# A change to a kernel

A Trainium2 kernel in raw Bass. Each change is traced through the code before it is run; then its result is given, and at the end why.

## The inputs

From the reference program:

~~~python
D_MODEL = 1024
BATCH = 1
SEQ = 256
DEPTH = 1
POOL_WIDTH = D_MODEL // 2
POOL_WINDOWS = (2, 4, 8, 16)
POOL_GROUPS = len(POOL_WINDOWS)
POOL_GC = POOL_WIDTH // POOL_GROUPS
HEAD_DIM = 64
ATTN_HEADS = (D_MODEL // 2) // HEAD_DIM
ATTN_WIDTH = ATTN_HEADS * HEAD_DIM
MOBA_BLOCK = 256
MOBA_TOPK = 3
QUERY_CHUNK = 64
ROPE_THETA = 500000.0
ROT_DIM = HEAD_DIM // 4
N_BRANCH = 2
IN_WIDTH = 2 * POOL_WIDTH + 4 * ATTN_WIDTH + N_BRANCH * D_MODEL
EPS = 1e-6
D_MIX = D_MODEL
RET_HEADS = 4
RET_DK = 128
RET_DV = 128
RET_CHUNK = 128
NSA_HEADS = 8
NSA_KV_GROUPS = 2
NSA_HPG = NSA_HEADS // NSA_KV_GROUPS
NSA_DH = 64
CMP_LEN = 32
CMP_STRIDE = 16
CMP_HID = 256
SEL_BLOCK = 64
SEL_TOPN = 16
WINDOW = 512
Q_BLOCK = 128
FORCED_SCORE = 1e9
ROPE_THETA_2 = 10000.0
PEER_HEADS = 8
PEER_NKEYS = 128
PEER_EXPERTS = PEER_NKEYS * PEER_NKEYS
PEER_TOPK = 16
PEER_DQ = 256
PEER_DHALF = PEER_DQ // 2
PEER_TOK_BLOCK = 128
NORM_EPS = 1e-6
KV_COLS = NSA_KV_GROUPS * NSA_DH
def setup_inputs(seed=0):
    out = dict(first_inputs(seed))
    for name, value in second_inputs(seed + 1).items():
        if name != "x":
            out[name + "_2"] = value
    return out
def setup_inputs(seed=0):
    import zlib
    import numpy as np
    out = dict(_drawn_inputs(seed))
    spreads = {}
    factors = {'b_ada': 8.0,
     'g_norm': 5.375,
     'pool_scale': 4.367,
     'b_ada_2': 3.038,
     'g_norm_mix_2': 7.641,
     'pe_cmp_k_2': 8.0,
     'pe_cmp_v_2': 7.079,
     'w_cmp_k1_2': 3.254,
     'b_cmp_k1_2': 8.0,
     'w_cmp_k2_2': 3.15,
     'b_cmp_v1_2': 40.959,
     'g_norm_ffn_2': 6.717,
     'g_norm_final_2': 7.839}
    for name, (base, spread) in spreads.items():
        noise = np.random.default_rng([zlib.crc32(name.encode()), seed]).standard_normal(out[name].shape)
        drawn = base * np.exp(spread * noise) if base else spread * noise
        out[name] = __import__('jax').numpy.asarray(drawn.astype(out[name].dtype))
    for name, factor in factors.items():
        out[name] = (out[name] * factor).astype(out[name].dtype)
    return out
~~~

## The kernel

This version passes the check below. Parts that the changes do not touch are left out, as marked.

~~~python
from contextlib import ExitStack
import numpy as np
import concourse.bass as bass
from concourse import mybir
F32 = mybir.dt.float32
F32R = mybir.dt.float32r
U32 = mybir.dt.uint32
ALU = mybir.AluOpType
ACT = mybir.ActivationFunctionType
AX = mybir.AxisListType.X
P = 128
T = 256
NT = T // P
D = 1024
C = D // P
EPS = 1e-6
ROOT_D = 32.0
PANEL = C * 512
SLOTS = 4
H = 8
NEG = -1e30
LOWEST = -3e38
NCMP = 15
# ... lines 24 to 29 stand in the diff
REP = P // FEW
NB = TD // BATCH
J0 = 44
STAGE = 8
ROW_BUFFERS = 6
TAKE = 8
SUM_COLUMN = [8 + 7 * k // 4 for k in range(FEW)]
EARLY_ROW = [100 + 2 * k for k in range(ROW_BUFFERS)]
ROW_COLUMN = [SUM_COLUMN[k] + 1 for k in range(FEW - ROW_BUFFERS)]
TAKE_COLUMN = [1 + k // 2 for k in range(TAKE)]
TAKE_COLUMN += [SUM_COLUMN[TAKE * (k // TAKE - 1)] + 1 + k % TAKE for k in range(TAKE, FEW)]
FOLD_COLUMN = 122
LATE_ORDER = [(1, 0), (1, 1), (0, 0), (0, 1)]
TAIL_ROWS = [(0, 0, FEW, 0), (0, FEW, 0, 1), (1, 0, 0, 0), (1, FEW, FEW, 1)]
LAST_BATCH = P - 4
GATE_LOAD = [10 + 16 * k for k in range(4)]
GATE_SUM = [20 + 16 * k for k in range(4)]
GATE_ROW = [48, 80]
GATE_ADD = [54, 86]
UP_SPLIT = 4
GS_GROUP = 2
POOL_UP = []
DVE_UP = list(range(P))
BATCH_COLUMN = [J0 + (LAST_BATCH - J0) * m // (NB - 1) for m in range(NB)]
# ... lines 54 to 62 left out
STREAM += [("in2", 5, PANEL, "pe"), ("in2b", None, C * 280, "pe"), ("in2", 4, PANEL, "pe"),
# ... lines 64 to 80 left out
def ada_after(order, done):
    out = []
    while done[0] < len(ADA) and ADA[done[0]] < order:
        out.append(ADA[done[0]])
        done[0] += 1
    return out
def steps():
# ... lines 88 to 147 left out
    out.extend(("sum", last, c) for c in range(4, C))
# ... lines 149 to 166 left out
    both = lambda i: [("proj", "in2", i, t) for t in range(NT)]
# ... lines 168 to 237 left out
HIGH_AT = [("hT3", 0), ("G", 14336), ("G", 7168), ("hT3", 0), ("G", 14336), ("G", 7168), ("G", 12288)]
HIGH_AT += [(("hT3", 0), ("G", 14336), ("G", 2048))[k % 3] for k in range(13)]
HIGH_AT += [("ring", 1536), ("hT3", 0), ("G", 9216), ("ring", 1536)]
HIGH_AT += [("hT3", 0), ("G", 7168), ("ring", 1536), ("G", 12288)]
HIGH_AT += [("G", 2048), ("G", 7168), ("G", 12800), ("ring", 1536), ("G", 5120), ("ring", 5632)]
HIGH_AT += [("G", 2048), ("G", 7168), ("ring", 1536), ("hT3", 0), ("G", 7168), ("ring", 1536), ("hT3", 0), ("G", 7168)]
HIGH_AT += [("G", 2048), ("G", 5120), ("hT3", 0), ("ring", 5632)]
# ... lines 245 to 263 left out
        both = np.stack([np.cos(ang), np.sin(ang)], 1).astype(f)
# ... lines 265 to 292 left out
    pack = lambda xs: np.ascontiguousarray(np.concatenate([np.asarray(x, f) for _, x in xs], 1))
    offsets = {}
    for xs in (parts, keep):
        at = 0
        for name, x in xs:
            offsets[name] = (at, x.shape[1])
            at += x.shape[1]
    return pack(parts), pack(keep), np.ascontiguousarray(band.reshape(P, -1), dtype=f), offsets
def program(nc, d, out):
    offsets = d["offsets"]
    with ExitStack() as ctx:
        address = {}
        def sb(name, cols):
            address[name] = (nc.sbuf_base + 31) // 32 * 32
            return ctx.enter_context(nc.sbuf_tensor(name, [P, cols], F32))
        sem = lambda name: ctx.enter_context(nc.semaphore(name))
        G = sb("G", P * T)
        ring = sb("ring", (RAW + 2 * SPLIT) * D)
        x = sb("x", NT * D)
        hT3 = sb("hT3", C * T)
        rows = sb("rows", 3 * D)
        gateA, gfin, gateB = (rows[:, k * D:(k + 1) * D] for k in range(3))
        n_tab, n_keep = d["tab"].shape[1], d["keep"].shape[1]
# ... lines 316 to 321 stand in the diff
        gs_r = over("gs_r", "x", 0, 2 * GS_GROUP * (2 * TD + FEW))
        wq_high_r = over("wq_high_r", "G", TMP + 9216, 3 * HALF)
        wq_low_r = over("wq_low_r", "G", 0, TMP)
        places = {place: over(f"{place[0]}_{place[1]}_r", place[0], place[1] + (TMP if place[0] == "G" else 0), HALF)
                  for place in dict.fromkeys(HIGH_AT + SPLIT_ROWS)}
# ... lines 327 to 333 stand in the diff
            if len(dims) == 1:
                return v
            names = "abcd"[:len(dims)]
            sizes = {names[k]: dims[k] for k in range(1, len(dims))}
            return v.rearrange(f"p ({' '.join(names)}) -> p {' '.join(names)}", **sizes)
        def table(name, *dims):
            at, n = offsets[name]
            return view(keep if name in ("ident", "iota", "ones", "lane") else tab, at, *(dims or (n,)))
        slot = [view(G, k * PANEL, PANEL) for k in range(SLOTS)]
        tmp = lambda off, *dims: view(G, TMP + off, *dims)
        rtm = lambda off, *dims: view(ring, off, *dims)
        ident, ones = table("ident"), table("ones")
        rope1 = table("rope1", 2, NT, 8)
        ropeR = table("ropeR", 2, NT, 64)
        ropeN = table("ropeN", 2, NT, 32)
        decay = table("decay", 4, 3 * P)
        mask = table("mask")
        cmpadd, cmpok = table("cmpadd", NT, NCMP), table("cmpok", NT, NCMP)
        acc = [view(tab, n_tab + 512 * k, 512) for k in range(2)]
        gate2 = view(tab, offsets["decay"][0], D)
        xv = view(x, 0, NT, D)
        hT = [tmp(0, C, T), tmp(0, C, T), tmp(5120, C, T)]
        x0_high, x0_low = (view(places[p], 0, C, T) for p in SPLIT_ROWS[:2])
        x1_high, x1_low = (view(places[p], 0, C, T) for p in (("ring", 3584), ("G", 0)))
        up_high = [view(places["ring", 5632], 1024 * k, 4, T) for k in range(2)]
        up_rows_low = [view(places["G", 0], 1024 * k, 4, T) for k in range(2)]
        mT_high = [view(places[p], 0, C, T) for p in (("G", 5120), ("ring", 3584))]
        mT_low = [view(places[p], 0, C, T) for p in (("ring", 5632), ("G", 0))]
        xn = [tmp(12288, NT, D), tmp(9216, NT, D), tmp(9216, NT, D)]
        row = view(G, TMP + 2048, 512)[0:1, :]
# ... lines 364 to 371 left out
        pbuf = [rtm(384 * k, 384) for k in range(2)] + [rows[:, 0:384]]
# ... lines 373 to 380 left out
        kv_twice = view(hT3, 0, 4, NT, 2 * P)
# ... lines 382 to 394 left out
        def col(*dims):
            n = int(np.prod(dims))
            v = view(small, s_at[0], *dims)
# ... lines 398 to 416 left out
        s_all = tmp(4096, NT, 16, P)
        v16, i16u = tmp(8192, NT, 16, K16), tmp(8704, NT, 16, K16)
        cand = tmp(9728, H, K16, K16)
        eq = tmp(11776, H, K16, K16)
        tv = tmp(13824, H, K16)
        tju = tmp(13952, H, K16)
        taf = tmp(14208, 2, H, K16)
        sel3 = tmp(14464, 3, NT, P)
        sm8 = tmp(15232, H)
        stage = tmp(15360, 2, STAGE, FEW)
        row_buffer = [tmp(8192 + k * D, D) for k in range(ROW_BUFFERS)]
        few = tmp(14336, D)
        flat = view(tab, 6 * BATCH * P, P)
        row_id, z_id, row_w, row_z = (view(tab, 6 * BATCH * P + P + FEW * k, FEW) for k in range(4))
        O1 = [view(hot_r, 512 * k, BATCH, P) for k in range(2)]
        O2 = [view(hot_r, 1024 + 1024 * k, BATCH, 2, P) for k in range(2)]
        picks = view(x, D, 2, T)
        w_low = [view(x, 512 * k, BATCH, P) for k in range(2)]
        w_both = view(w_both_r, 0, 2, T)
        gate_half = view(tab, 0, 4, 512)
        gate_acc = [view(tab, 2048 + 512 * k, 512) for k in range(2)]
        gs = [view(gs_r, GS_GROUP * (2 * TD + FEW) * k, GS_GROUP, 2 * TD + FEW) for k in range(2)]
        raw = view(ring, 0, RAW, D)
# ... lines 440 to 445 stand in the diff
        z_few = nc.dram_tensor("z_few", (P, P, FEW), F32, kind="Internal").ap()
        z_cells = z_few.rearrange("i j (f o) -> (i j f) o", o=1)
        up_rows = d["up"].rearrange("j i d -> (j i) d")
        iota = table("iota")
        pair = [None] + [ctx.enter_context(nc.psum_tensor(f"banks{2 * b}", [P, 1024], F32)) for b in (1, 2)]
        ps = [ctx.enter_context(nc.psum_tensor(f"bank{b}", [P, 512], F32)) for b in (0, 1, 6, 7)]
        ps = ps[0:2] + [pair[1 + b // 2][:, (b % 2) * 512:(b % 2) * 512 + 512] for b in range(4)] + ps[2:4]
        wpair = [view(pair[1 + b], 0, BATCH, 2, P) for b in range(2)]
        row_sum = pair[1][:, :]
        full = [sem(f"bank{b}_full") for b in range(6)]
        freed = [sem(f"bank{b}_freed") for b in range(6)]
        panel_in = [[sem(f"panel_in{k}_{half}") for half in range(2)] for k in range(SLOTS)]
        first_in = sem("first_in")
        row_full, row_copied, row_cols, start_cols = sem("row_full"), sem("row_copied"), sem("row_cols"), sem("start_cols")
        squares = sem("squares")
        x_turned = sem("x_turned")
        x_added, xg_ready, squares_b = sem("x_added"), sem("xg_ready"), sem("squares_b")
        consts_in, tables_in, band_in = sem("consts_in"), sem("tables_in"), sem("band_in")
        gateA_in, w2_in = sem("gateA_in"), sem("w2_in")
        x_in, twice_ready = sem("x_in"), sem("twice_ready")
        acc_ready = sem("acc_ready")
        dve_chain = sem("dve_chain")
        var_ready, rstd_ready, xn_ready = sem("var_ready"), sem("rstd_ready"), sem("xn_ready")
        c2_exp, half_set = sem("c2_exp"), sem("half_set")
        mod_ready = sem("mod_ready")
        smax, sexp, snorm = sem("smax"), sem("sexp"), sem("snorm")
        pv_done = sem("pv_done")
        o_freed, ret_merged, stats_done = sem("o_freed"), sem("ret_merged"), sem("stats_done")
        y_ready, y_pool_ready = sem("y_ready"), sem("y_pool_ready")
        merged_ready = sem("merged_ready")
        x_ready, kc_cleared, ret_normed = sem("x_ready"), sem("kc_cleared"), sem("ret_normed")
        blk_ready, cmp_ready, cmpe, cmpp = sem("blk_ready"), sem("cmp_ready"), sem("cmpe"), sem("cmpp")
        ret_copied = sem("ret_copied")
        ret_p, ret_done, gn_var, gn_rstd = sem("ret_p"), sem("ret_done"), sem("gn_var"), sem("gn_rstd")
        sel_ready = sem("sel_ready")
        wexp, wexp_in = sem("wexp"), sem("wexp_in")
        selT_full = sem("selT_full")
        raw_in = [sem(f"raw_in{k}") for k in range(RAW)]
        high_ready, low_ready = sem("high_ready"), sem("low_ready")
        up_low_dve, up_low_pool = sem("up_low_dve"), sem("up_low_pool")
# ... lines 486 to 491 stand in the diff
        split_high, split_low, split_low_dve, split_part = (sem(f"split_{k}") for k in ("high", "low", "low_dve", "part"))
        up_high_ready, m_high_ready = sem("up_high_ready"), sem("m_high_ready")
        x1_high_ready, x1_low_ready = sem("x1_high_ready"), sem("x1_low_ready")
        h_high_ready, h_low_ready = sem("h_high_ready"), sem("h_low_ready")
        col_done, gelu_done = sem("col_done"), sem("gelu_done")
        picks_copied, w_added, w_low_copied = sem("picks_copied"), sem("w_added"), sem("w_low_copied")
        x_saved, x_reloaded = sem("x_saved"), sem("x_reloaded")
        hot_ready, w_full = sem("hot_ready"), sem("w_full")
        w_done, w_copied, z_done = sem("w_done"), sem("w_copied"), sem("z_done")
        gs_high, gs_low = sem("gs_high"), sem("gs_low")
        gate_in, gate_step, gate_full = sem("gate_in"), sem("gate_step"), sem("gate_full")
        sum_done, gated, y2_ready, squares2 = sem("sum_done"), sem("gated"), sem("y2_ready"), sem("squares2")
        out_ready, stored = sem("out_ready"), sem("stored")
        ring_free = sem("ring_free")
        def head_buffer(hh):
            return hh % 2 if hh < H else hh % 3
        def bank_to_fill(eng, s):
            b, _, before, _ = USE[s]
            if before:
                eng.wait_ge(freed[b], before)
            return ps[b]
        def bank_full(ins, s):
            ins.then_inc(full[USE[s][0]], 1)
# ... lines 515 to 550 left out
        def unit_views(k):
            n, half = UNITS[k]
            at = (n % SLOTS) * PANEL
            if STREAM[n][0] in ("poolup", "attnup"):
                cols = slice(half * 512, (half + 1) * 512)
                raw_half, low = (view(v, at, 4, D)[:, :, cols] for v in (G, wq_low_r))
                words = HALF
            else:
                words = STREAM[n][2] // 2
                raw_half, low = (view(v, at + half * words, 4, words // 4) for v in (G, wq_low_r))
            high = view(places[HIGH_AT[k]], 0, 4, words // 4)
# ... lines 562 to 576 left out
        def wq_half(h):
# ... lines 578 to 580 left out
            high = view(wq_high_r, ((h + 1) % 3) * HALF, HALF)
            return n, slot[n % SLOTS][:, part], high, view(wq_low_r, at, HALF)
        def with_weights(j):
            return BATCH * sum(column < j for column in KEEP_COLUMN)
        def late_columns(j):
            return sum(with_weights(k) > 0 for k in range(j + 1))
# ... lines 587 to 597 left out
        def _(sp):
# ... lines 599 to 625 left out
            for n in range(RAW, 2 * P):
# ... lines 627 to 632 left out
                if RAW + STAGE - 1 <= n < P + RAW and (n - RAW + 1) % STAGE == 0:
                    m = (n - RAW + 1) // STAGE - 1
                    sp.wait_ge(gelu_done, STAGE * (m + 1))
                    sp.dma_start(z_few[:, m * STAGE:(m + 1) * STAGE, :], stage[:, m % 2]).then_inc(z_stored[m % 2], 16)
# ... lines 637 to 644 left out
            sp.wait_ge(col_done, P + 64)
# ... lines 646 to 657 left out
        def _(pool):
# ... lines 659 to 699 left out
            def take(k):
                m = k // TAKE
                if k == 0:
                    for half in range(2):
                        pool.wait_ge(z_stored[half], 16 * (P // STAGE // 2))
# ... lines 705 to 728 left out
        def _(act):
# ... lines 730 to 734 left out
            for t in range(NT):
                nc.scalar.activation(xn[0][:, t, :], xv[:, t, :], ACT.Copy, scale=rstd[:, t:t + 1]).then_inc(xn_ready, 1)
            act.wait_ge(row_full, 1)
            nc.scalar.activation(row, ps[6][0:1, :], ACT.Copy).then_inc(row_copied, 1)
# ... lines 739 to 747 left out
            def x0_high_part(t, half):
                evacuated(act, ("xT", 0, t, half))
                c, tok = slice(4 * half, 4 * half + 4), slice(t * P, (t + 1) * P)
                nc.scalar.activation(x0_high[:, c, tok], hT[0][:, c, tok], ACT.Copy).then_inc(x0_high_ready, 1)
            def unit_high(k):
# ... lines 753 to 763 left out
                nc.scalar.activation(high, raw_half, ACT.Copy).then_inc(split_high, 1)
            def expert_high(n):
                act.wait_ge(raw_in[n % RAW], 16 * (n // RAW + 1))
                nc.scalar.activation(split_parts(n)[:, 0, :], raw[:, n % RAW, :], ACT.Copy).then_inc(high_ready, 1)
            def query_high(h):
# ... lines 769 to 775 left out
                nc.scalar.activation(high, raw_half, ACT.Copy).then_inc(wq_high, 1)
            for s in STEPS:
# ... lines 778 to 781 left out
                elif kind == "xT" and s[1] > 0:
# ... lines 783 to 786 left out
                    dst, ready = (x1_high, x1_high_ready) if b == 1 else (h_high, h_high_ready)
# ... lines 788 to 809 left out
                elif kind == "xout":
                    act.wait_ge(rstd_ready, 3)
                    for t in range(NT):
                        nc.scalar.activation(xv[:, t, :], xg[:, t, :], ACT.Copy, scale=r_pair[:, t, 0:1]).then_inc(x_ready, 1)
                elif kind == "twice":
                    k, which = s[1], (0, 1, 2, 4)[(2, 0, 1, 3)[s[1]]]
                    for t in range(NT):
# ... lines 817 to 819 left out
                        nc.scalar.activation(dst, src.unsqueeze(2).to_broadcast([P, 2, 2, 64]), ACT.Copy).then_inc(twice_ready, 1)
                elif kind == "proj":
# ... lines 822 to 824 left out
                    elif name == "in1" and i in (4, 0):
                        src = bank_read(act, s)
                        dst = v_nat if i == 4 else u_nat
                        bank_free(nc.scalar.activation(dst[:, t, :], src[:, :], ACT.Copy), s)
                    elif name == "in1" and i in (5, 1):
# ... lines 830 to 832 left out
                        bank_free(nc.scalar.activation(z[:, t, :], src[:, :], ACT.Copy, scale=0.5), s)
# ... lines 834 to 840 left out
                    elif name == "in2" and i == 2:
                        src = bank_read(act, s)
                        bank_free(nc.scalar.activation(v_nat[:, t, :], src[:, :], ACT.Copy), s)
                    elif name == "in2" and i == 3:
                        src = bank_read(act, s)
                        nc.scalar.activation(eza[:, t, :], src[:, :], ACT.Tanh, scale=0.5)
                        bank_free(nc.scalar.activation(za[:, t, :], src[:, :], ACT.Copy, scale=0.5), s)
                elif kind == "qkT" or kind == "rT":
                    src = bank_read(act, s)
                    dst = qkT[:, s[1], :, s[2] * P:(s[2] + 1) * P]
                    bank_free(nc.scalar.activation(dst, src[:, :].rearrange("p (c n) -> p c n", c=4), ACT.Copy), s)
                elif kind == "nqT":
                    src = bank_read(act, s)
                    dst = nqT[:, :, s[1] * P:(s[1] + 1) * P]
                    bank_free(nc.scalar.activation(dst, src[:, :].rearrange("p (c n) -> p c n", c=4), ACT.Copy), s)
                elif kind == "kvT":
                    src = bank_read(act, s)[:, :].rearrange("p (g n) -> p g n", g=2)
                    dst = kvT[:, s[1], :, :]
                    if s[1] < 2:
                        nc.scalar.activation(dst[0:64, :, :], src[0:64, :, :], ACT.Copy)
                        ins = nc.scalar.activation(dst[64:P, :, 0:T - 1], src[64:P, :, 1:T], ACT.Copy)
                    else:
                        ins = nc.scalar.activation(dst, src, ACT.Copy)
# ... lines 864 to 866 left out
                elif kind == "pT":
# ... lines 868 to 871 left out
                    bank_free(nc.scalar.activation(ptbuf[hh % 2], src[:, 0:384], ACT.Copy), s)
                elif kind == "poolT":
                    src = bank_read(act, s)
                    bank_free(nc.scalar.activation(dT[:, 2 * s[1]:2 * s[1] + 2, :],
                                                   src[:, :].rearrange("p (g n) -> p g n", g=2), ACT.Copy), s)
                elif kind in ("oT", "upT"):
                    src = bank_read(act, s)
                    dst = up_high[1 if kind == "oT" else 0][:, :, s[1] * P:(s[1] + 1) * P]
                    nc.scalar.activation(dst, src[:, :].rearrange("p (c n) -> p c n", c=4), ACT.Copy).then_inc(up_high_ready, 1)
                elif kind == "mT":
# ... lines 882 to 884 left out
                    nc.scalar.activation(dst, src[:, :].rearrange("p (c n) -> p c n", c=4), ACT.Copy).then_inc(m_high_ready, 1)
# ... lines 886 to 888 left out
                elif kind == "retC":
                    act.wait_ge(ret_done, 4)
                    for t in range(NT):
                        nc.scalar.activation(merged[1][:, t, 0:512], ps[4 + t][:, :], ACT.Copy).then_inc(ret_copied, 1)
                elif kind == "hid":
                    src = bank_read(act, s)[0:2 * NCMP, 0:2 * P].rearrange("p (c n) -> p c n", c=2)
                    bank_free(nc.scalar.activation(hid_nat[0:2 * NCMP, s[1]], src, ACT.Copy), s)
# ... lines 896 to 901 left out
                elif kind == "cmpK":
                    src = bank_read(act, s)
                    act.wait_ge(kc_cleared, 1)
                    for odd in range(2):
                        rows = slice(64 * odd, 64 * odd + 64)
                        ins = nc.scalar.activation(kcT[rows, :, odd, :],
                                                   src[rows, 0:30].rearrange("p (g n) -> p g n", g=2), ACT.Copy)
                    bank_free(ins, s)
                elif kind == "cmpV":
                    src = bank_read(act, s)
                    bank_free(nc.scalar.activation(vcomp[0:NCMP, :, :], src[0:NCMP, 0:128]
                                                   .rearrange("p (g e) -> p g e", g=2), ACT.Copy), s)
# ... lines 914 to 916 left out
                elif kind == "cmpT":
                    src = bank_read(act, s)
                    bank_free(nc.scalar.activation(pcT[:, s[1], :], src[:, 0:P], ACT.Copy), s)
                elif kind == "peerq":
                    if s[1] % 2 == 0 and s[1] < 6:
                        for h in (s[1] + 2, s[1] + 3):
                            query_high(h)
                    elif s[1] == 6:
                        for n in range(SPLIT):
                            expert_high(n)
                    src = bank_read(act, s)
                    bank_free(nc.scalar.activation(qpT[:, 2 * s[1]:2 * s[1] + 2, :],
                                                   src[:, :].rearrange("p (g n) -> p g n", g=2), ACT.Copy), s)
                elif kind == "peers":
                    src = bank_read(act, s)
                    t, part = divmod(s[1], 4)
                    bank_free(nc.scalar.activation(s_all[:, t, 4 * part:4 * part + 4, :],
                                                   src[:, :].rearrange("p (g n) -> p g n", g=4), ACT.Copy), s)
                if kind == "wout":
                    _, b, half, t = s
                    k, c = 4 * b + 2 * t + half, slice(half * 512, (half + 1) * 512)
                    act.wait_ge(x_added, k + 1)
                    ins = nc.scalar.activation(xn[1][:, t, c], xv[:, t, c], ACT.Square, accum_out=sqx[:, t, half:half + 1])
                    if b == 0:
                        act.wait_ge(xg_ready, k + 1)
                        ins = nc.scalar.activation(ps[4 + 2 * half + t][:, :], xg[:, t, c], ACT.Square, accum_out=sqg[:, t, half:half + 1])
                    ins.then_inc(squares_b, 1)
                if s == ("proj", "in2", 4, 1):
# ... lines 945 to 951 stand in the diff
                    nc.scalar.activation(zbuf[:, 0:done], src[:, 0:done], ACT.Gelu_apprx_tanh)
                if done < TD:
                    nc.scalar.activation(Gv[:, j, done:TD], src[:, done:TD], ACT.Gelu_apprx_tanh)
                if j % STAGE == 0 and m >= 2:
                    act.wait_ge(z_stored[m % 2], 16 * (m // 2))
                ins = nc.scalar.activation(stage[:, m % 2, j % STAGE, :], src[:, TD:T], ACT.Gelu_apprx_tanh)
                ins.then_inc(gelu_done, 1)
            def copy_low(m):
                act.wait_ge(w_full, m + 1)
                if m >= 2:
                    act.wait_ge(w_added, m - 1)
                nc.scalar.activation(w_low[m % 2], wpair[m % 2][:, :, 1, :], ACT.Copy).then_inc(w_low_copied, 1)
            def keep_weights(m):
                act.wait_ge(w_added, m + 1)
                lo = before_weights(m)
                src = wpair[m % 2][:, :, 0, :].rearrange("p t j -> p j t")
# ... lines 968 to 973 stand in the diff
                if j == J0 - 2:
                    act.wait_ge(x_saved, 16)
                    act.wait_ge(selT_full, 1)
                    nc.scalar.activation(w_both[:, 0, :], pick[2], ACT.Copy).then_inc(picks_copied, 1)
                    nc.scalar.activation(picks, ps[4][:, :].rearrange("p (r t) -> p r t", r=2), ACT.Copy).then_inc(picks_copied, 1)
                if j == J0 - 4:
                    act.wait_ge(wexp_in, 1)
                    nc.scalar.activation(sel3[:, 2], sel3[:, 2], ACT.Exp).then_inc(wexp, 1)
                    nc.scalar.activation(dummy[:, 2:3], ones[:, 0:1], ACT.Gelu_apprx_tanh)
                if j in BATCH_COLUMN:
                    copy_low(BATCH_COLUMN.index(j))
                if j in KEEP_COLUMN:
                    keep_weights(KEEP_COLUMN.index(j))
            act.wait_ge(w_done, NB)
            for n in range(P):
                if n < SPLIT:
                    act.wait_ge(col_done, P - SPLIT + n + 1)
                else:
                    act.wait_ge(col_done, P + max(n - UP_SPLIT + 1, 0))
                expert_high(P + n)
                if n % GS_GROUP == 0:
                    k, part = n // GS_GROUP, slice(n, n + GS_GROUP)
                    if k >= 2:
                        act.wait_ge(col_done, P + GS_GROUP * (k - 1))
                    if late_columns(n + GS_GROUP - 1):
                        act.wait_ge(z_done, late_columns(n + GS_GROUP - 1))
                    nc.scalar.activation(gs[k % 2][:, :, 0:TD], Gv[:, part, :], ACT.Copy)
                    nc.scalar.activation(gs[k % 2][:, :, TD:TD + FEW], Gv[:, part, 0:FEW], ACT.Copy).then_inc(gs_high, 1)
            act.wait_ge(few_added, 2)
            for half in range(2):
                c = slice(half * 512, (half + 1) * 512)
                act.wait_ge(sum_done, half + 1)
                nc.scalar.activation(few[0:FEW, c], ps[6 + half][FEW:P, :], ACT.Copy).then_inc(few_moved, 1)
# ... lines 1007 to 1012 left out
        def _(pe_):
# ... lines 1014 to 1029 left out
            def make_row():
                w = slot[ROWS[0] % SLOTS].rearrange("p (c n) -> p c n", c=C)
                for half in range(2):
                    wait_panel(pe_, ROWS[0], (half,))
                    for c in range(4 * half, 4 * half + 4):
                        ins = mm(ps[6][0:1, :], c1[:, c:c + 1], w[:, c, :], start=(c == 0), stop=(c == C - 1))
# ... lines 1036 to 1060 left out
            def products(k, outs, x_high, x_low, chunk, x_ready, thirds=(0, 1, 2)):
                _, w_high, w_low = unit_views(k)
                begins, ends = chunk == 0, UNIT_END[k] in STEPS
                if 0 in thirds:
                    pe_.wait_ge(split_high, k + 1)
                    x_ready(0)
                    for o, tok, _ in outs:
                        for c in range(4):
                            mm(o, x_high[:, chunk + c, tok], w_high[:, c, :], start=(begins and c == 0), stop=False,
                               skip_group_check=True)
                if 1 in thirds:
                    x_ready(1)
                    for o, tok, _ in outs:
                        for c in range(4):
                            mm(o, x_low[:, chunk + c, tok], w_high[:, c, :], start=False, stop=False, skip_group_check=True)
# ... lines 1076 to 1078 left out
                for o, tok, step in outs:
                    for c in range(4):
                        ins = mm(o, x_high[:, chunk + c, tok], w_low[:, c, :], start=False, stop=(ends and c == 3),
                                 skip_group_check=True)
# ... lines 1083 to 1086 left out
            def row_high(units, o, tok, x_high, x_ready):
                for k in units:
# ... lines 1089 to 1092 left out
                    for c in range(4):
                        mm(o, x_high[:, 4 * half + c, tok], w_high[:, c, :], start=(half == 0 and c == 0), stop=False,
                           skip_group_check=True)
                    wait_low(pe_, k)
                    for c in range(4):
                        mm(o, x_high[:, 4 * half + c, tok], w_low[:, c, :], start=False, stop=False, skip_group_check=True)
            def row_low(units, o, tok, x_low, x_ready):
                for k in units:
# ... lines 1101 to 1103 left out
                    for c in range(4):
                        ins = mm(o, x_low[:, 4 * half + c, tok], w_high[:, c, :], start=False, stop=(half == 1 and c == 3),
                                 skip_group_check=True)
# ... lines 1107 to 1118 left out
            for s in STEPS:
# ... lines 1120 to 1230 left out
                elif kind == "pv":
# ... lines 1232 to 1247 left out
                    mm(ps[6][:, cols], pt[:, 0:P], v[0], start=first, stop=last, skip_group_check=True)
                    mm(ps[7][:, cols], pt[:, P:2 * P], v[0], start=first, stop=False, skip_group_check=True)
                    mm(ps[7][:, cols], pt[:, 2 * P:3 * P], v[1], start=False, stop=last, skip_group_check=True)\
                        .then_inc(pv_done, 1)
                elif kind == "poolT":
# ... lines 1253 to 1258 left out
                    for k in range(2):
                        g = 2 * half + k
                        mm(bank[:, k * T:(k + 1) * T], u_nat[:, 0, g * P:(g + 1) * P], band[:, 0, g, :],
                           start=True, stop=False, skip_group_check=True)
                        ins = mm(bank[:, k * T + P:(k + 1) * T], u_nat[:, 1, g * P:(g + 1) * P], band[:, 1, g, P:T],
                                 start=False, stop=True, skip_group_check=True)
# ... lines 1265 to 1381 left out
                elif kind == "retO":
# ... lines 1383 to 1389 left out
                    mm(ps[4][:, c], r[:, 0:P], v_nat[:, 0, c], start=True, stop=True, skip_group_check=True)
                    mm(ps[5][:, c], r[:, P:T], v_nat[:, 0, c], start=True, stop=False, skip_group_check=True)
                    mm(ps[5][:, c], r[:, T:3 * P], v_nat[:, 1, c], start=False, stop=True, skip_group_check=True)\
# ... lines 1393 to 1398 left out
                elif kind == "cmpO":
# ... lines 1400 to 1402 left out
                    mm(ps[6 + t][:, :], pcT[:, t, :], vbd.rearrange("p h e -> p (h e)"), start=False, stop=False,
                       skip_group_check=True)
                elif kind == "peerq":
# ... lines 1406 to 1410 left out
                    for half in range(2):
# ... lines 1412 to 1416 left out
                        for g, (o, q) in enumerate(outs):
                            for c in range(4):
                                mm(o, high[:, c, q], h_high[:, 4 * half + c, :], start=(half == 0 and c == 0 and g % 2 == 0),
                                   stop=False, skip_group_check=True)
                        pe_.wait_ge(wq_low, h + 1)
                        for o, q in outs:
                            for c in range(4):
                                mm(o, low[:, c, q], h_high[:, 4 * half + c, :], start=False, stop=False, skip_group_check=True)
                        pe_.wait_ge(h_low_ready, 1 + half)
                        for g, (o, q) in enumerate(outs):
                            for c in range(4):
                                ins = mm(o, high[:, c, q], h_low[:, 4 * half + c, :], start=False, stop=(half == 1 and c == 3),
                                         skip_group_check=True)
                            if half == 1 and g % 2 == 1:
                                bank_full(ins, ("peerq", k + g // 2))
                            elif g == 3:
                                ins.then_inc(wq_done, 1)
                elif kind == "peers":
                    t, part = divmod(s[1], 4)
                    w = wait_panel(pe_, AT[("subkeys", None)])[:, 0:2048].rearrange("p (g n) -> p g n", g=16)
                    bank = bank_to_fill(pe_, s)
                    for g in range(4):
                        if t == 0 and g % 2 == 0:
                            evacuated(pe_, ("peerq", 2 * part + g // 2))
                        ins = mm(bank[:, g * P:(g + 1) * P], qpT[:, 4 * part + g, t * P:(t + 1) * P], w[:, 4 * part + g, :],
                                 start=True, stop=True)
                    bank_full(ins, s)
            for b in range(6):
                pe_.wait_ge(freed[b], freed_count[b])
            pe_.wait_ge(o_freed, 4)
            def down(j):
                w = [wsplit[:, j % SPLIT, part, :].rearrange("p (c i) -> p c i", c=C) for part in range(2)]
# ... lines 1449 to 1461 stand in the diff
                if m >= 2:
                    pe_.wait_ge(w_done, m - 1)
                    pe_.wait_ge(w_copied, m - 1)
                for t in range(BATCH):
                    ins = mm(wpair[m % 2][:, t, :, :], O1[m % 2][:, t, :], O2[m % 2][:, t, :, :], start=True, stop=True)
                ins.then_inc(w_full, 1)
            pe_.wait_ge(h_high_ready, 1)
            pe_.wait_ge(h_low_ready, 1)
            for j in range(P):
                if j == J0 - 2:
                    pe_.wait_ge(sel_ready, 1)
                    for k in range(3):
                        for t in range(NT):
                            ins = nc.tensor.transpose(pick[k][:, t * P:(t + 1) * P], sel3[:, k, t, :], ident)
                    ins.then_inc(selT_full, 1)
                down(j)
                if j in BATCH_COLUMN:
                    weights(BATCH_COLUMN.index(j))
            def up_parts(n):
                g, w = gs[n // GS_GROUP % 2][:, n % GS_GROUP, :], split_parts(P + n)
                first, both, first_low = g[:, FEW:TD], g[:, TD:TD + 2 * FEW], g[:, TD + 2 * FEW:2 * TD + FEW]
                halves = [(half, slice(half * 512, (half + 1) * 512)) for half in range(2)]
                return first, both, first_low, w, halves
            def up(n):
# ... lines 1486 to 1488 left out
                for half, cols in halves:
                    mm(ps[4 + half][:, :], first, w[:, 0, cols], start=(n == 0), stop=False, skip_group_check=True)
# ... lines 1491 to 1493 left out
                for half, cols in halves:
                    mm(ps[6 + half][:, :], both, w[:, 0, cols], start=(n == 0), stop=False, skip_group_check=True)
                for half, cols in halves:
                    mm(ps[4 + half][:, :], first_low, w[:, 0, cols], start=False, stop=False, skip_group_check=True)
                wait_up_low(pe_, n)
                for half, cols in halves:
                    mm(ps[4 + half][:, :], first, w[:, 1, cols], start=False, stop=False, skip_group_check=True)
                for half, cols in halves:
                    ins = mm(ps[6 + half][:, :], both, w[:, 1, cols], start=False, stop=False, skip_group_check=True)
                ins.then_inc(col_done, 1)
# ... lines 1504 to 1507 left out
            def last_up(n):
# ... lines 1509 to 1513 left out
                for half, cols in halves:
                    mm(ps[6 + half][:, :], both, w[:, 0, cols], start=False, stop=False, skip_group_check=True)
                    mm(ps[6 + half][:, :], both, w[:, 1, cols], start=False, stop=True, skip_group_check=True).then_inc(sum_done, 1)
                for half, cols in halves:
                    mm(ps[4 + half][:, :], first, w[:, 0, cols], start=False, stop=False, skip_group_check=True)
                    mm(ps[4 + half][:, :], first_low, w[:, 0, cols], start=False, stop=False, skip_group_check=True)
                    mm(ps[4 + half][:, :], first, w[:, 1, cols], start=False, stop=True, skip_group_check=True).then_inc(sum_done, 1)
# ... lines 1521 to 1524 left out
        def _(dve):
# ... lines 1526 to 1563 left out
            def ada(s):
# ... lines 1565 to 1572 left out
                for c in range(C):
                    sum_step(n, k, c, part, a)
            def sum_step(n, k, c, part, a):
                w = wait_panel(dve, n, (2 * c // C,)).rearrange("p (c n) -> p c n", c=C)
# ... lines 1577 to 1579 left out
                else:
                    ins = stt(out=a if c == C - 1 else part, in0=w[:, c, :], scalar=cc[:, c:c + 1], in1=part,
                              op0=ALU.mult, op1=ALU.add)
                if c < C - 1:
# ... lines 1584 to 1678 left out
            for s in STEPS:
# ... lines 1680 to 1745 left out
                elif kind == "sum":
# ... lines 1747 to 1751 left out
                    if c == C - 1:
# ... lines 1753 to 1918 left out
            for half in range(2):
# ... lines 1920 to 1923 left out
                tt(h_low[:, c, :], hT[2][:, c, :], h_high[:, c, :].bitcast(F32), ALU.subtract).then_inc(h_low_ready, 1)
# ... lines 1925 to 1928 left out
            def top16(*several):
                done = [0] * len(several)
                for step in range(5):
                    lo = slice(0, 8) if step < 3 else slice(8, 16)
                    for k, (values, best, where) in enumerate(several):
                        if step:
                            dve.wait_ge(dve_chain, done[k])
# ... lines 1936 to 1941 left out
                        done[k] = mark(ins)
                dve.wait_ge(dve_chain, done[-1])
# ... lines 1944 to 2001 left out
                              scalar=picks[:, 1, tok:tok + 1],
                              in1=w_both[:, :, tok:tok + 1].bitcast(F32).to_broadcast([P, 2, P]), op0=ALU.is_equal, op1=ALU.mult)
                ins.then_inc(hot_ready, 1)
            def add_low(m):
                dve.wait_ge(w_low_copied, m + 1)
                high = wpair[m % 2][:, :, 0, :]
                tt(high, high, w_low[m % 2], ALU.add).then_inc(w_added, 1)
            def weigh(m):
                dve.wait_ge(w_copied, m + 1)
                hi = before_weights(m)
                g = Gv[:, 0:hi, m * BATCH:(m + 1) * BATCH]
                tt(g, wpair[m % 2][:, :, 0, :].rearrange("p t j -> p j t")[:, 0:hi, :], g, ALU.mult).then_inc(w_done, 1)
            def gate_sum(step):
                c, k = step % C, step // C
                w, scale = gate_half[:, c % 4, :], sc2[:, c:c + 1]
                if step % 4 == 0:
                    dve.wait_ge(gate_in, 16 * (step // 4 + 1))
                if c == 0:
                    ts(gate_acc[k], w, scale, None, ALU.mult).then_inc(gate_step, 1)
                else:
                    dve.wait_ge(gate_step, step)
                    stt(out=gate_acc[k], in0=w, scalar=scale, in1=gate_acc[k], op0=ALU.mult, op1=ALU.add).then_inc(gate_step, 1)
            def weigh_late(j):
# ... lines 2025 to 2033 stand in the diff
                    add_low(BATCH_COLUMN.index(j))
                if j in KEEP_COLUMN:
                    weigh(KEEP_COLUMN.index(j))
                if j in BATCH_COLUMN and BATCH_COLUMN.index(j) + 2 < NB:
                    build(BATCH_COLUMN.index(j) + 2)
            def add_row(k):
                b, m = k % ROW_BUFFERS, k // TAKE
                if k % TAKE == 0:
                    part = slice(k, k + TAKE)
                    dve.wait_ge(z_taken[m % 2], 16 * TAKE * (m // 2 + 1))
                    dve.wait_ge(few_named, 3 * REP)
                    tt(row_w[:, part], row_w[:, part], row_z[:, part], ALU.mult).then_inc(few_weighed, 1)
                    dve.wait_ge(few_weighed, m + 1)
                dve.wait_ge(row_fetched[b], 16 * (k // ROW_BUFFERS + 1))
                if k == 0:
                    ins = ts(row_sum, row_buffer[b], row_w[:, 0:1], None, ALU.mult)
                else:
                    dve.wait_ge(row_used, k)
                    ins = stt(out=row_sum, in0=row_buffer[b], scalar=row_w[:, k:k + 1], in1=row_sum, op0=ALU.mult, op1=ALU.add)
                ins.then_inc(row_used, 1)
            for n in range(P):
                if n % GS_GROUP == 0:
                    k = n // GS_GROUP
                    g = gs[k % 2]
                    dve.wait_ge(gs_high, k + 1)
                    tt(g[:, :, TD + FEW:2 * TD + FEW], Gv[:, n:n + GS_GROUP, :], g[:, :, 0:TD].bitcast(F32), ALU.subtract)\
                        .then_inc(gs_low, 1)
                if n in DVE_UP:
                    w = split_parts(P + n)
                    dve.wait_ge(high_ready, P + n + 1)
                    tt(w[:, 1, :], raw[:, n % RAW, :], w[:, 0, :].bitcast(F32), ALU.subtract).then_inc(up_low_dve, 1)
# ... lines 2065 to 2115 left out
def kernel(**inputs):
# ... lines 2117 to 2126 left out
    arrays = {
# ... lines 2128 to 2149 left out
        "down": a["peer_down_2"][0].reshape(P, P, C, P).transpose(1, 3, 2, 0).reshape(P, P, -1),
# ... lines 2151 to 2162 left out
~~~

## The check

Each version is built for the chip and then run in the instruction-level simulator with its race detector on. The run must end, and the outputs must be finite and agree with the reference within bounds. A version can fail by a data race, a semaphore race, a deadlock, NaN or inf, wrong values, a read of memory that it has not written, or a refusal by the build. The simulator fills memory that was never written with NaN and refuses most reads of bytes that still belong to an earlier tile.

## Change 1, to the kernel above

~~~diff
--- before.py
+++ after.py
@@ -24,6 +24,7 @@
 K16 = 16
 RAW = 4
 SPLIT = 2
+JOINED = 46
 BATCH = 4
 FEW = 64
 TD = T - FEW
@@ -316,6 +317,7 @@
         tab = sb("tab", n_tab + 1024)
         keep = sb("keep", n_keep)
         small = sb("small", 744)
+        z_low = sb("z_low", T)[:, :]
         TMP = SLOTS * PANEL
         HALF = PANEL // 2
         over = lambda name, first, off, cols: nc.alloc_sbuf_tensor_at(name, [P, cols], F32R, offset=address[first] + 4 * off)
@@ -327,7 +329,8 @@
         w_both_r = over("w_both_r", "x", D + 2 * T, 2 * T)
         hot_r = over("hot_r", "tab", 0, 6 * BATCH * P)
         split_r = over("split_r", "ring", RAW * D, 2 * SPLIT * D)
-        h_high_r, h_low_r = over("h_high_r", "rows", 0, C * T), over("h_low_r", "hT3", 0, C * T)
+        h_both_r = over("h_both_r", "hT3", 0, 2 * C * T)
+        h_low_r, h_high_r = h_both_r[:, 0:C * T], h_both_r[:, C * T:2 * C * T]
         def view(tensor, off, *dims):
             n = int(np.prod(dims))
             v = tensor[:, off:off + n]
@@ -440,6 +443,7 @@
         wsplit = view(split_r, 0, SPLIT, 2, D)
         h_high = view(h_high_r, 0, C, T)
         h_low = view(h_low_r, 0, C, T)
+        h_both = view(h_both_r, 0, 2, C, T)
         up_split = [wsplit[:, 0], wsplit[:, 1], view(h_high_r, 0, 2, D), view(h_low_r, 0, 2, D)]
         x_back, gfin2, fin = view(G, 0, NT, D), view(G, 2 * D, D), view(G, 4 * D, NT, D)
         Gv = view(G, 0, P, TD)
@@ -486,6 +490,7 @@
         few_named, few_weighed, row_used = sem("few_named"), sem("few_weighed"), sem("row_used")
         row_fetched = [sem(f"row_fetched{k}") for k in range(ROW_BUFFERS)]
         z_stored, z_taken = ([sem(f"{name}{k}") for k in range(2)] for name in ("z_stored", "z_taken"))
+        low_summed, z_low_moved, z_joined = sem("low_summed"), sem("z_low_moved"), sem("z_joined")
         few_moved, few_added, gate_added = sem("few_moved"), sem("few_added"), sem("gate_added")
         wq_high, wq_low, wq_done = sem("wq_high"), sem("wq_low"), sem("wq_done")
         x0_high_ready, x0_low_ready = sem("x0_high_ready"), sem("x0_low_ready")
@@ -945,7 +950,9 @@
                     act.dma_start(w2k, d["w2k"]).then_inc(w2_in, 16)
                     act.dma_start(w2v, d["w2v"]).then_inc(w2_in, 16)
             def gelu(j):
-                src, done, m = ps[j % 2][:, 0:T], with_weights(j), j // STAGE
+                src, done, m = ps[j % 2][:, 0:T] if j < JOINED else ps[j % 2][:, T:2 * T], with_weights(j), j // STAGE
+                if j >= JOINED:
+                    act.wait_ge(z_joined, j - JOINED + 1)
                 if done:
                     if with_weights(j - 1):
                         act.wait_ge(z_done, late_columns(j - 1))
@@ -968,6 +975,11 @@
                 nc.scalar.activation(Gv[:, lo:P, m * BATCH:(m + 1) * BATCH], src[:, lo:P, :], ACT.Copy).then_inc(w_copied, 1)
             nc.scalar.activation(dummy[:, 3:4], ones[:, 0:1], ACT.Gelu_apprx_tanh)
             for j in range(P):
+                if j >= JOINED:
+                    act.wait_ge(low_summed, j - JOINED + 1)
+                    if j > JOINED:
+                        act.wait_ge(z_joined, j - JOINED)
+                    nc.scalar.activation(z_low, ps[j % 2][:, 0:T], ACT.Copy).then_inc(z_low_moved, 1)
                 act.wait_ge(col_done, j + 1)
                 expert_high(j + SPLIT) if j + SPLIT < P else None
                 gelu(j)
@@ -1449,13 +1461,18 @@
                 if j >= 2:
                     pe_.wait_ge(gelu_done, j - 1)
                 pe_.wait_ge(high_ready, j + 1)
-                o = ps[j % 2][:, 0:T]
+                o = ps[j % 2][:, 0:T] if j < JOINED else ps[j % 2][:, T:2 * T]
                 for c in range(C):
-                    mm(o, w[0][:, c, :], h_high[:, c, :], start=(c == 0), stop=False)
-                    mm(o, w[0][:, c, :], h_low[:, c, :], start=False, stop=False)
+                    if j < JOINED:
+                        mm(o, w[0][:, c, :], h_high[:, c, :], start=(c == 0), stop=False)
+                        mm(o, w[0][:, c, :], h_low[:, c, :], start=False, stop=False)
+                    else:
+                        ins = mm(ps[j % 2][:, :], w[0][:, c, :], h_both[:, :, c, :], start=(c == 0), stop=False, skip_group_check=True)
+                if j >= JOINED:
+                    ins.then_inc(low_summed, 1)
                 pe_.wait_ge(low_ready, j + 1)
                 for c in range(C):
-                    ins = mm(o, w[1][:, c, :], h_high[:, c, :], start=False, stop=(c == C - 1))
+                    ins = mm(o, w[1][:, c, :], h_high[:, c, :], start=False, stop=(c == C - 1), skip_group_check=(j >= JOINED))
                 ins.then_inc(col_done, 1)
             def weights(m):
                 pe_.wait_ge(hot_ready, m + 1)
@@ -2025,9 +2042,16 @@
                 dve.wait_ge(gelu_done, j + 1)
                 g = Gv[:, j, 0:with_weights(j)]
                 tt(g, zbuf[:, 0:with_weights(j)], g, ALU.mult).then_inc(z_done, 1)
+            def join(j):
+                dve.wait_ge(col_done, j + 1)
+                dve.wait_ge(z_low_moved, j - JOINED + 1)
+                z = ps[j % 2][:, T:2 * T]
+                tt(z, z, z_low, ALU.add).then_inc(z_joined, 1)
             for m in range(2):
                 build(m)
             for j in range(J0, P):
+                if j >= JOINED:
+                    join(j)
                 if with_weights(j):
                     weigh_late(j)
                 if j in BATCH_COLUMN:
~~~

### Trace

1. The hunks, in order.
- `JOINED = 46`, a new constant.
- `z_low = sb("z_low", T)`: 256 fp32 columns, 1 KiB more SBUF per partition.
- `h_both_r` over `hT3`, `2 * C * T` = 4096 words, sliced into `h_low_r` and `h_high_r`.
- `h_both = view(h_both_r, 0, 2, C, T)`, shape [P, 2, 8, 256].
- Semaphores `low_summed`, `z_low_moved`, `z_joined`.
- `gelu(j)`: for j ≥ 46 it reads `ps[j % 2][:, T:2 * T]` after `z_joined`.
- ScalarE column loop: a copy of `ps[j % 2][:, 0:T]` into `z_low` after `low_summed`.
- `down(j)`: one 512-column matmul per chunk, an increment of `low_summed`, then the `w[1]` matmuls into columns 256:512.
- VectorE: `join(j)` adds `z_low` into `ps[j % 2][:, T:2 * T]`.

2. Does the new overlay land on the same bytes? `hT3 = sb("hT3", C * T)` takes 2048 words, 8192 bytes, a multiple of 32, and `rows = sb("rows", 3 * D)` follows it directly. Words 0:2048 of `h_both_r` are `hT3`, the old `h_low_r`. Words 2048:4096 are `rows[:, 0:2048]`, the old `h_high_r`. The addresses agree, and 4096 words lie inside the 5120 of the two tensors. `h_high` and `h_low` are views of the new name, so their writers write under it: the copy with `dst ... (h_high, h_high_ready)` and `tt(h_low[:, c, :], hT[2][:, c, :], ...)`. TensorE waits on `h_high_ready` and `h_low_ready` before the column loop. Whether `view` accepts a slice of a slice depends on the builder, which the printed lines do not show.

3. Are the new operands legal? `h_both[:, :, c, :]` is [P, 2, 256], with a step of 2048 elements along a row of 4096, so it stays inside the partition. It has 512 moving columns, and the output `ps[j % 2][:, :]` is 512 fp32, exactly one bank. `tt(z, z, z_low, ALU.add)` takes one tensor input from PSUM and one from SBUF, and writes fp32 to PSUM. The SBUF total cannot be formed, since `n_tab` and `n_keep` come from lines left out.

4. Do the sums come out right for j = 46? The matmul at c = 0 has `start=True` and writes all 512 columns of bank `ps[0]`. Index 0 of `h_both` is the low part, so after c = 7 columns 0:256 hold `w[0]·h_low` and columns 256:512 hold `w[0]·h_high`. The `w[1]` matmuls have `start=False` and add `w[1]·h_high` to 256:512, whose bits the earlier matmuls set. `join` adds the low half. These are the three products of the old code, so the arithmetic is unchanged.

5. Semaphore counts. For j = 46 to 127, `low_summed`, `z_low_moved` and `z_joined` each get one increment per column, from one engine each, 82 in all. The waits ask for `j - JOINED + 1`: 1 at j = 46, 41 at j = 86, 82 at j = 127. The wait `z_joined ≥ j - JOINED` asks for 1 at j = 47 and 81 at j = 127. The VectorE loop `range(J0, P)` starts at 44 and so covers every joined column. Each wait value is reached by one instruction only.

6. Is the single `z_low` buffer safe? The copy for j = 47 waits `z_joined ≥ 1`, raised by the add of `join(46)`, which is the reader of the previous contents. `join(47)` waits `z_low_moved ≥ 2`, raised by that copy. Both directions are ordered, and the first read follows the write at j = 46.

7. Is the bank safe across columns? `down(j)` waits `gelu_done ≥ j - 1`, raised by the last activation of `gelu(j - 2)`. That gelu waited `z_joined`, and the join waited `z_low_moved`, so the copy and the add of column j − 2 are finished. At j = 46 and 47 the earlier users are `gelu(44)` and `gelu(45)`, under the same wait. `join(j)` itself waits `col_done ≥ j + 1`, so TensorE has left the bank, and `gelu(j)` follows the join.

8. Is the bank safe inside one column? Take j = 46, bank `ps[0]`.
- TensorE: the matmul at c = 7 does `ins.then_inc(low_summed, 1)`. Next come `pe_.wait_ge(low_ready, 47)` and eight matmuls into `ps[0][:, 256:512]`, the last raising `col_done` to 47.
- ScalarE: `act.wait_ge(low_summed, 1)`, then `activation(z_low, ps[0][:, 0:256], ACT.Copy)`. The line `act.wait_ge(col_done, j + 1)` stands after the copy, not before it.
- Could `low_ready` order the `w[1]` matmuls behind the copy? Its producer is in lines left out. The diff adds no wait on `z_low_moved` to any engine other than in `join`. The high part of expert 46 came from `expert_high(j + SPLIT)` at ScalarE's column 44, earlier than the copy, so a chain through `high_ready` starts ahead of the copy and does not place the matmuls behind it.
- One increment therefore releases both the ScalarE read of columns 0:256 and the TensorE writes to columns 256:512.

`ps[0]` is `bank0`, [P, 512] fp32, one 2 KiB bank, and both accesses cover all 128 partitions, hence all four quadrants. The Trainium skill, in "PSUM — Partial Sum Buffer", states that two engines on one bank and quadrant at once collide even at disjoint columns, and that the guard must go by bank, not by address. Its allowance for reading a partial sum in mid-group holds for a synchronised read, and nothing here holds TensorE back during this read. The same pair recurs at j = 86 on `ps[0]` and at j = 127 on `ps[1]`. This is an unordered PSUM bank conflict.

9. Is there a cycle of waits? ScalarE's copy at j needs `low_summed`, which needs `gelu_done ≥ j - 1` and `high_ready ≥ j + 1`, both raised in ScalarE's column j − 2. `gelu(j)` needs `join(j)`, which needs VectorE to finish column j − 1: `weigh_late` waits `gelu_done ≥ j`, already raised, and `add_low` and `weigh` wait on `copy_low` and `keep_weights`, which stand at the end of ScalarE's column j − 1, ahead of its wait for `join(j)`. At j = 44, `add_low(0)` needs `w_full ≥ 1`, which follows `build(0)`, issued before the loop. Column 45 of ScalarE does not wait on a join. If the low parts of the experts were made on VectorE inside this loop a cycle could form, but the printed loop holds no such line. `KEEP_COLUMN` is defined in lines left out; both engines test it at the same j. No cycle appears in the printed lines.

10. Weighing. The overlay, the operands, the counts, `z_low` and the reuse of a bank between columns all close on quoted lines. Values would be right in a simulation that ran the accesses one after another, because the copy reads columns that the later matmuls leave alone. The fault in step 8 is a missing order that exists on every schedule, first at j = 46: the ScalarE copy from `ps[0][:, 0:256]` against the `w[1]` matmuls into `ps[0][:, 256:512]`. A refusal for the extra 1 KiB of SBUF would come earlier but cannot be shown from the printed lines. The forecast is a data race in the form of a PSUM bank conflict; a detector that compared addresses only would let the version pass.

Verdict before the run: it fails with a data race (chance of passing: 22 in 100).

### Result

The version failed with a data race.

~~~text
PsumBankConflict: PSUM bank conflict (core 0): Activation READ(bank0) and the earlier PE WRITE(bank0) both use PSUM bank 4, partitions 0-31, and nothing orders them: the earlier instruction is PE instruction #3168 and engine Activation is only synchronized with PE instructions through #3160.
Prior Instruction I-8286 :  PE Matmult out=[dt.float32@bank0_set+256:[[512, 128], [1, 256]]] in=[dt.float32r@h_both_r_67_set+3840:[[4096, 128], [1, 256]], dt.float32r@split_r_66_set+1920:[[4096, 128], [1, 128]]] start_tensor_calc=False stop_tensor_calc=True tile_size=(128, 128) tile_position=(0, 0)  update:S[col_done]++1
Current Instruction I-2586 : ACT Activation wait:S[low_summed]>=1 out=[dt.float32@z_low_set:[[256, 128], [1, 256]]] in=[dt.float32@bank0_set:[[512, 128], [1, 256]], 0, 1, 0] func=ActivationFunctionType.Copy  update:S[z_low_moved]++1
~~~

## Trying a fix

Step 8 found this fault: `low_summed` ≥ 1 (j = 46) orders the `z_low` copy after PE #3160, the c = 7 matmul, while #3168 is the last `w[1]` matmul. `down(j)` must wait for `z_low_moved`; moving the copy behind `col_done` would defeat the early copy.

~~~diff
--- before.py
+++ after.py
@@ -1471,4 +1471,5 @@
                 if j >= JOINED:
                     ins.then_inc(low_summed, 1)
+                    pe_.wait_ge(z_low_moved, j - JOINED + 1)
                 pe_.wait_ge(low_ready, j + 1)
                 for c in range(C):
~~~

TensorE now leaves the bank alone from the c = 7 matmul until the copy completes, at each of the 82 joined columns. The new risk is a cycle: the copy at j needs `join(j - 1)` and ScalarE's column j − 1, which need `col_done` ≥ j and `weights` of column j − 1, all earlier in TensorE's order. The counts match `join`. Left-out waits and later bank users keep some doubt. Chance of passing: 85 in 100.

The patched version passed the check.

The run confirms that the added wait on `z_low_moved` closes the conflict and brings no deadlock in the simulator; it was not run on a chip. This cures the fault: the copy now completes before the `w[1]` matmuls, which therefore also wait for what stands ahead of the copy: ScalarE's column j − 1 and, from j = 47, `join(j - 1)`. The forecast's `join(j - 1)` is not needed at j = 46, because the wait stands under `if j > JOINED:`. The printed column loop shows no second place to mend.

## Why change 1 failed

The rule comes from the Trainium skill, "PSUM — Partial Sum Buffer": a PSUM guard goes by bank and quadrant, and disjoint columns give no protection. Before the change, ScalarE read this bank in the column loop only in `gelu(j)`, behind `act.wait_ge(col_done, j + 1)`, so the last matmul of the column had completed. On a chip, by that page, accesses that overlap in time raise `PSUM_COLLISION`, and the reader mostly gets wrong data.

The trace in hindsight. The forecast was right, and step 8 decided it. Its sentence that one increment releases both accesses is wrong, though: `low_summed` releases only the ScalarE read, while TensorE's `w[1]` matmuls wait for `low_ready`. Step 4 says that the arithmetic is unchanged; that holds for the three products only, since the `h_low` product is now summed apart and added last, so the rounding can differ.

Steps 2 and 3 left two doubts to unprinted lines, `view` on a slice of a slice and the extra 1 KiB of SBUF; the version was built and ran, which settles both. Step 8 could not see the producer of `low_ready`; the message shows that it did not order the pair. Step 10's doubt is settled too: for this pair the detector compares banks, not addresses.

The patched version keeps `h_both`, `z_low`, `low_summed` and the waits on `z_joined`, so its pass bears out steps 4 to 7 in the simulator. It also agrees with step 9, which could not see `KEEP_COLUMN`, though with one wait more on TensorE.

To carry over. When a change lets ScalarE or VectorE read or write part of a PSUM bank early, list the matmuls that follow the one carrying the awaited increment: if any writes the same bank and quadrant, even at other columns, either those matmuls must be ordered behind that access or that access behind the last of them, by a wait or a chain of waits.
